# A change to a kernel

A Trainium2 kernel in Tile for eight cores. Each change is traced through the code before it is run; then its result is given, and at the end why.

## The inputs

From the reference program:

~~~python
D_MODEL = 1024
BATCH = 1
SEQ = 2048
DEPTH = 1
HEAD_DIM = 64
D_DIFF = D_MODEL // 2
D_DIL = D_MODEL - D_DIFF
DIFF_V_DIM = 2 * HEAD_DIM
N_HEADS_DIFF = D_DIFF // DIFF_V_DIM
N_HEADS_DIL = D_DIL // HEAD_DIM
D_MIX = D_DIFF + D_DIL
D_IN = 3 * D_DIFF + 3 * D_DIL
DIL_PATTERNS = ((128, 1), (512, 4), (2048, 16))
DIL_BLOCK = 64
Q_BLOCK = 128
D_FF = 4 * D_MODEL
D_PLE = 256
ROPE_THETA = 10000.0
NORM_EPS = 1e-6
SUBLN_EPS = 1e-5
NEG_INF = -1e30
kernel_name = "hybrid_diffattn_dilated_encoder_layer"
_drawn_inputs = setup_float32
def setup_float32(seed: int = 0) -> dict:
    key = jax.random.key(0)
    ks = jax.random.split(key, 20)
    f32 = jnp.float32
    nrm = lambda k, shape, s: jax.random.normal(k, shape, f32) * s
    gain = lambda k, shape: 1.0 + 0.05 * jax.random.normal(k, shape, f32)
    return {
        "x": jax.random.normal(ks[0], (BATCH, SEQ, D_MODEL), f32),
        "p": jax.random.normal(ks[1], (DEPTH, BATCH, SEQ, D_PLE), f32),
        "w_in": nrm(ks[2], (DEPTH, D_MODEL, D_IN), D_MODEL ** -0.5),
        "w_out": nrm(ks[3], (DEPTH, D_MIX, D_MODEL), D_MIX ** -0.5),
        "g_mix": gain(ks[4], (DEPTH, D_MODEL)),
        "lambda_q1": nrm(ks[5], (DEPTH, HEAD_DIM), 0.1),
        "lambda_k1": nrm(ks[6], (DEPTH, HEAD_DIM), 0.1),
        "lambda_q2": nrm(ks[7], (DEPTH, HEAD_DIM), 0.1),
        "lambda_k2": nrm(ks[8], (DEPTH, HEAD_DIM), 0.1),
        "g_subln": gain(ks[9], (DEPTH, DIFF_V_DIM)),
        "g_mlp": gain(ks[10], (DEPTH, D_MODEL)),
        "w_up": nrm(ks[11], (DEPTH, D_MODEL, D_FF), D_MODEL ** -0.5),
        "w_down": nrm(ks[12], (DEPTH, D_FF, D_MODEL), 0.5 * D_FF ** -0.5),
        "g_ple": gain(ks[13], (DEPTH, D_MODEL)),
        "w_ple_gate": nrm(ks[14], (DEPTH, D_MODEL, D_MODEL), D_MODEL ** -0.5),
        "w_ple_proj": nrm(ks[15], (DEPTH, D_PLE, D_MODEL), D_PLE ** -0.5),
        "g_final": gain(ks[16], (D_MODEL,)),
    }
def setup_float32(seed=0):
    import zlib
    import numpy as np
    out = dict(_drawn_inputs(seed))
    spreads = {}
    factors = {'lambda_q1': 8.0, 'lambda_k2': 3.149, 'g_ple': 7.338}
    for name, (base, spread) in spreads.items():
        noise = np.random.default_rng([zlib.crc32(name.encode()), seed]).standard_normal(out[name].shape)
        drawn = base * np.exp(spread * noise) if base else spread * noise
        out[name] = __import__('jax').numpy.asarray(drawn.astype(out[name].dtype))
    for name, factor in factors.items():
        out[name] = (out[name] * factor).astype(out[name].dtype)
    return out
def setup_inputs():
    return {k: jnp.asarray(v).astype(jnp.bfloat16) for k, v in setup_float32(0).items()}
~~~

## The kernel

This version passes the check below.

~~~python
import math
import numpy as np
import ml_dtypes
import concourse.bass as bass
import concourse.tile as tile
from concourse import mybir
BF = mybir.dt.bfloat16
F = mybir.dt.float32
ACT = mybir.ActivationFunctionType
ALU = mybir.AluOpType
AX = mybir.AxisListType
RG = [list(range(8))]
S = 2048
D = 1024
def input_shard_spec():
    return {
        "x": (None, ("core_a", "core_b", "hbm"), None),
        "p": (None, None, ("core_a", "core_b", "hbm"), None),
    }
def _tables():
    bf = ml_dtypes.bfloat16
    inv = 10000.0 ** (-np.arange(0, 64, 2, dtype=np.float32) / 64.0)
    ang = np.arange(S, dtype=np.float32)[None, :] * inv[:, None]
    cos, sin = np.cos(ang), np.sin(ang)
    cosT = np.concatenate([cos] * 4, axis=0)
    sinT = np.concatenate([-sin, sin, -sin, sin], axis=0)
    big = np.float32(3.3e38)
    pp = np.arange(128)[:, None]
    c = np.arange(256)[None, :]
    m = np.where((c >= pp) & (c <= pp + 128), big, 0.0)
    ma = np.concatenate([m[:, 128:256], m[:, 0:128], m, m, m], axis=1)
    m16 = np.where(np.abs(pp - np.arange(128)[None, :]) <= 64, big, 0.0)
    misc = np.concatenate([np.eye(128), m16, ma], axis=1)
    return (
        np.concatenate([cosT, sinT], axis=0).astype(np.float32).astype(bf),
        misc.astype(np.float32).astype(bf),
    )
def kernel(tc, ins, outs):
    nc = tc.nc
    trig_np, misc_np = _tables()
    trig = nc.inline_tensor(trig_np, name="trig")
    misc_d = nc.inline_tensor(misc_np, name="misc_tab")
    pid = nc.gpsimd.partition_id()
    KB = 1024
    from contextlib import ExitStack
    with ExitStack() as st:
        ov = st.enter_context(tc.sbuf_pool(name="ov", bufs=1))
        sb = st.enter_context(tc.sbuf_pool(name="sb", bufs=1))
        wk = st.enter_context(tc.sbuf_pool(name="wk", bufs=2))
        sm = st.enter_context(tc.sbuf_pool(name="sm", bufs=4))
        pb = st.enter_context(tc.psum_pool(name="pb", bufs=2))
        po = st.enter_context(tc.psum_pool(name="po", bufs=4))
        dr = st.enter_context(tc.tile_pool(name="dr", bufs=1, space=bass.MemoryType.DRAM))
        loads = []
        def wload(out, in_):
            i = nc.sync.dma_start(out=out, in_=in_)
            loads.append(i)
            if len(loads) > 2:
                tc.add_manual_dep(
                    i.ins, loads[-3].ins.name,
                    mybir.DependencyInfo(mybir.DependencyClass.Sync, mybir.DependencyReason.DATA),
                    reason="bounded prefetch",
                )
            return i
        xin = sb.tile([128, 2, D], BF, name="xin")
        for c in range(2):
            nc.sync.dma_start(out=xin[:, c, :], in_=ins["x"][0, 128 * c:128 * c + 128, :])
        misc = sb.tile([128, 1280], BF, name="misc")
        nc.scalar.dma_start(out=misc[:, 0:128], in_=misc_d[:, 0:128])
        ident, m16, ma = misc[:, 0:128], misc[:, 128:256], misc[:, 256:1280]
        growa = ov.tile([8, 128], BF, name="growa", offset=121 * KB)
        grow = ov.tile([32, 128], BF, name="grow", offset=122 * KB)
        nc.vector.memset(grow[:], 0.0)
        nc.scalar.dma_start(out=growa[:], in_=ins["g_mix"][0, :].rearrange("(k p) -> k p", p=128))
        cs = sb.tile([128, 2, 256], BF, name="cs")
        nc.gpsimd.dma_start(out=cs[:], in_=trig[:, bass.ds(pid * 256, 256)].rearrange("(a p) t -> p a t", a=2))
        win = {}
        order = [("kd", 512), ("qd", 0), ("kg", 2048), ("qg", 1536), ("vd", 1024), ("vg", 2560)]
        for i, (n, c0) in enumerate(order):
            t = ov.tile([128, 8, 512], BF, name=f"win_{n}", offset=8 * KB * i)
            win[n] = t
            wload(t[:], ins["w_in"][0, :, c0:c0 + 512].rearrange("(k p) n -> p k n", p=128))
        nc.sync.dma_start(out=grow[0:8, :], in_=ins["g_mlp"][0, :].rearrange("(k p) -> k p", p=128))
        nc.sync.dma_start(out=grow[8:16, :], in_=ins["g_ple"][0, :].rearrange("(k p) -> k p", p=128))
        nc.sync.dma_start(out=grow[16:17, :], in_=ins["g_subln"][0:1, :])
        nc.sync.dma_start(out=misc[:, 128:1280], in_=misc_d[:, 128:1280])
        lamv = ov.tile([128, 4, 64], BF, name="lamv", offset=117 * KB)
        for i, n in enumerate(["lambda_q1", "lambda_q2", "lambda_k1", "lambda_k2"]):
            nc.sync.dma_start(out=lamv[:, i, :], in_=ins[n][0, :].partition_broadcast(128))
        gfin = sb.tile([128, D], BF, name="gfin")
        nc.sync.dma_start(out=gfin[:], in_=ins["g_final"][:].partition_broadcast(128))
        prow = ov.tile([128, 2, 256], BF, name="prow", offset=116 * KB)
        nc.sync.dma_start(out=prow[:], in_=ins["p"][0, 0].rearrange("(c p) e -> p c e", c=2))
        RX, RO, R4 = 128 * KB, 136 * KB, 64 * KB
        w_gate = sb.tile([128, 8, D], BF, name="w_gate_s")
        w_ple = ov.tile([128, 2, D], BF, name="w_ple_s", offset=RX + 4 * KB)
        wload(w_ple[:], ins["w_ple_proj"][0].rearrange("(k p) n -> p k n", p=128))
        for hh in range(2):
            wload(w_gate[:, 4 * hh:4 * hh + 4, :], ins["w_ple_gate"][0, 512 * hh:512 * hh + 512, :].rearrange("(k p) n -> p k n", p=128))
        o = RO
        def at(shape, name, dt=BF, **kw):
            nonlocal o
            t = ov.tile(shape, dt, name=name, offset=o, **kw)
            n = 2 if dt == BF else 4
            for d in shape[1:]:
                n *= d
            o += (n + 31) // 32 * 32 * kw.get("bufs", 1)
            return t
        sK = at([64, 8, 2, 256], "sK")
        sQ = at([64, 8, 2, 2, 64], "sQ")
        sV = at([128, 8, 2, 130], "sV")
        o_end = o
        o = R4
        o_sDk = o
        sDk = at([64, 8, 256], "sDk")
        o_sDq = o
        sDq = at([64, 8, 256], "sDq")
        sVd = at([128, 8, 2, 64], "sVd")
        rVd = at([128, 16, 64], "rVd")
        Kd = at([65, 2560], "Kd")
        Qd = at([65, 2048], "Qd")
        V1 = at([128, 17, 128], "V1")
        V4 = at([128, 5, 4, 128], "V4")
        V16 = at([128, 16, 128], "V16")
        assert o <= 99 * KB, o
        o = 99 * KB
        rK = at([65, 8, 2, 256], "rK")
        rQ = at([65, 8, 2, 2, 64], "rQ")
        rV = at([128, 8, 2, 130], "rV")
        o_pt = max(o, 116 * KB)
        assert o_pt + 12 * KB <= RX, o
        nc.vector.memset(sV[:, :, :, 128:130], 1.0)
        nc.vector.memset(rK[64:65, :, :, :], 1.0)
        nc.vector.memset(rQ[64:65, :, :, :, :], 0.0)
        nc.vector.memset(Kd[64:65, :], 0.0)
        nc.vector.memset(Kd[64:65, 256:2304], 1.0)
        zt = ov.tile([128, 2, 64], BF, name="zt", offset=120 * KB)
        nc.vector.memset(zt[:], 0.0)
        vpad = dr.tile([2560, 64], BF, name="vpad")
        nc.sync.dma_start(out=vpad[0:256, :].rearrange("(t p) d -> p t d", p=128), in_=zt[:])
        nc.sync.dma_start(out=vpad[2304:2560, :].rearrange("(t p) d -> p t d", p=128), in_=zt[:])
        def late_consts():
            nc.gpsimd.memset(Kd[0:64, 0:256], 0.0)
            nc.gpsimd.memset(Kd[0:64, 2304:2560], 0.0)
            nc.gpsimd.memset(Qd[64:65, :], 0.0)
            nc.gpsimd.memset(V1[:, :, 64:128], 1.0)
            nc.gpsimd.memset(V1[0:64, 0, 64:128], 0.0)
            nc.gpsimd.memset(V1[64:128, 16, 64:128], 0.0)
            nc.gpsimd.memset(V4[:, :, :, 64:128], 1.0)
            nc.gpsimd.memset(V4[0:64, 0, :, 64:128], 0.0)
            nc.gpsimd.memset(V4[64:128, 4, :, 64:128], 0.0)
            nc.gpsimd.memset(V16[:, :, 64:128], 1.0)
        gcol = sb.tile([128, 32], F, name="gcol")
        gsub = sb.tile([128, 1], F, name="gsub")
        neglam = sb.tile([128, 1], F, name="neglam")
        def gains(src, lo, n):
            gps = po.tile([128, 32], BF, name="one")
            nc.tensor.transpose(gps[:, 0:n], src[0:n, :], ident[0:n, 0:n])
            nc.vector.tensor_copy(gcol[:, lo:lo + n], gps[:, 0:n])
        def late_gains():
            gains(grow, 8, 24)
            nc.vector.tensor_scalar(gsub[:], gcol[:, 24:25], 1.0 - (0.8 - 0.6), None, op0=ALU.mult)
            lamp = ov.tile([128, 2, 64], F, name="lamp", offset=118 * KB)
            nc.vector.tensor_tensor(lamp[:], lamv[:, 0:2, :], lamv[:, 2:4, :], op=ALU.mult)
            lams = sb.tile([128, 2], F, name="lams")
            nc.vector.tensor_reduce(lams[:], lamp[:], axis=AX.X, op=ALU.add)
            lame = sb.tile([128, 2], F, name="lame")
            nc.scalar.activation(lame[:], lams[:], ACT.Exp)
            lam_init = 0.8 - 0.6 * math.exp(0.0)
            nc.vector.scalar_tensor_tensor(neglam[:], lame[:, 1:2], -lam_init, lame[:, 0:1], op0=ALU.add, op1=ALU.subtract)
        gains(growa, 0, 8)
        mhalf = sb.tile([128, 4], F, name="mhalf")
        nc.vector.memset(mhalf[:], -0.5)
        def rsqrt(out, in_, eps, n):
            t = sm.tile([128, n], F, name=f"rs_in{n}")
            nc.gpsimd.tensor_scalar(t[:], in_, eps, None, op0=ALU.add)
            nc.gpsimd.tensor_tensor(out, t[:], mhalf[:, 0:n], op=ALU.pow)
        def rstd_of(in_ap, n, eps, width):
            junk = wk.tile([128, width], BF, name=f"junk{width}", bufs=1)
            ss = sm.tile([128, 1], F, name="ss")
            nc.scalar.activation(junk[:], in_ap, ACT.Square, scale=1.0 / math.sqrt(n), accum_out=ss[:])
            r = sm.tile([128, 1], F, name="rstd")
            rsqrt(r[:], ss[:], eps, 1)
            return r
        def norm_T(in_ap, gbase, out_ap):
            r = rstd_of(in_ap, D, 1e-6, D)
            hn = wk.tile([128, D], BF, name="hn", bufs=1)
            nc.vector.tensor_scalar(hn[:], in_ap, r[:], None, op0=ALU.mult)
            tp = po.tile([128, 8, 128], BF, name="one")
            for k in range(8):
                nc.tensor.transpose(tp[:, k, :], hn[:, 128 * k:128 * k + 128], ident)
            nc.vector.tensor_tensor(
                out_ap, tp[:], gcol[:, gbase:gbase + 8].unsqueeze(2).broadcast_to([128, 8, 128]), op=ALU.mult)
        xT = ov.tile([128, 8, 256], BF, name="xT", offset=RX)
        for c in range(2):
            norm_T(xin[:, c, :], 0, xT[:, :, 128 * c:128 * c + 128])
        ropen = [0]
        def rope_block(wt):
            ps = pb.tile([128, 4, 256], F, name="big")
            for b in range(4):
                for k in range(8):
                    nc.tensor.matmul(ps[:, b, :], wt[:, k, 128 * b:128 * b + 128], xT[:, k, :], start=(k == 0), stop=(k == 7))
            i = ropen[0] % 2
            ropen[0] += 1
            raw = ov.tile([128, 4, 256], BF, name=f"raw{ropen[0]}", offset=(48 + 8 * i) * KB)
            sw = ov.tile([128, 4, 256], BF, name=f"sw{ropen[0]}", offset=(50 + 8 * i) * KB)
            m1 = ov.tile([128, 4, 256], BF, name=f"m1{ropen[0]}", offset=(52 + 8 * i) * KB)
            m2 = ov.tile([128, 4, 256], BF, name=f"m2{ropen[0]}", offset=(54 + 8 * i) * KB)
            nc.scalar.copy(raw[:], ps[:])
            for g in range(4):
                nc.vector.tensor_copy(sw[32 * g:32 * g + 32, :, :], raw[32 * (g ^ 1):32 * (g ^ 1) + 32, :, :])
            nc.vector.tensor_tensor(m1[:], raw[:], cs[:, 0, :].unsqueeze(1).broadcast_to([128, 4, 256]), op=ALU.mult)
            nc.vector.tensor_tensor(m2[:], sw[:], cs[:, 1, :].unsqueeze(1).broadcast_to([128, 4, 256]), op=ALU.mult)
            return m1, m2
        def a2a(dst, src, pattern):
            with tc.collective(replica_groups=RG, shared_outs=[dst], sems=1) as cc:
                (recv,) = cc.sems
                inc = cc.remote_dma_broadcast_einops(dst, src, remote_sem=recv, rearrange=pattern)
                cc.wait_inc(recv, inc, acquire=[dst])
        PAT = "R p S f -> S p R f"
        dK = rK[0:64].rearrange("p s m r -> p s (m r)")
        dQ = rQ[0:64].rearrange("p s m c i -> p s (m c i)")
        dKg = Kd[0:64, 256:2304].rearrange("p (s r) -> p s r", s=8)
        dQg = Qd[0:64, :].rearrange("p (s r) -> p s r", s=8)
        dV = rV[:].rearrange("p s c d -> p s (c d)")
        dVg = rVd[:].rearrange("p (s c) d -> p s (c d)", s=8)
        def v_block(wt, evac):
            for c in range(2):
                ps = po.tile([128, 512], F, name="one")
                for k in range(8):
                    nc.tensor.matmul(ps[:], xT[:, k, 128 * c:128 * c + 128], wt[:, k, :], start=(k == 0), stop=(k == 7))
                evac(c, ps)
        with tc.collective(replica_groups=RG, shared_outs=[dK, dQ, dKg, dQg, dV, dVg], sems=6) as cc:
            incs = []
            def send(i, dst, src):
                incs.append(cc.remote_dma_broadcast_einops(dst, src, remote_sem=cc.sems[i], rearrange=PAT))
            def wait(i, dst):
                cc.wait_inc(cc.sems[i], incs[i], acquire=[dst])
            m1, m2 = rope_block(win["kd"])
            sK5 = sK[:].rearrange("p (h u) m r -> p h u m r", u=2)
            for m in range(2):
                q = slice(64 * m, 64 * m + 64)
                nc.vector.tensor_tensor(sK5[:, :, 0, m, :], m1[q], m2[q], op=ALU.add)
            nc.vector.tensor_copy(sK5[:, :, 1, :, :], sK5[:, :, 0, :, :])
            send(0, dK, sK[:].rearrange("p s m r -> p s (m r)"))
            late_consts()
            m1, m2 = rope_block(win["qd"])
            for m in range(2):
                q = slice(64 * m, 64 * m + 64)
                for c in range(2):
                    v1 = m1[q, :, 128 * c:128 * c + 128].rearrange("p h (u i) -> p h u i", u=2)
                    v2 = m2[q, :, 128 * c:128 * c + 128].rearrange("p h (u i) -> p h u i", u=2)
                    ov_ = sQ[:, :, m, c, :].rearrange("p (h u) i -> p h u i", u=2)
                    nc.vector.tensor_tensor(ov_, v1, v2, op=ALU.add)
            send(1, dQ, sQ[:].rearrange("p s m c i -> p s (m c i)"))
            for i, n, dst, rdst in ((2, "kg", sDk, dKg), (3, "qg", sDq, dQg)):
                m1, m2 = rope_block(win[n])
                d4 = dst[:].rearrange("p (b u) r -> p b u r", u=2)
                for u in range(2):
                    q = slice(64 * u, 64 * u + 64)
                    nc.vector.tensor_tensor(d4[:, :, u, :], m1[q], m2[q], op=ALU.add)
                send(i, rdst, dst[:])
            wait(0, dK)
            wait(1, dQ)
            v_block(win["vd"], lambda c, ps: nc.scalar.copy(
                sV[:, :, c, 0:128].rearrange("p (h u) d -> p h u d", u=2),
                ps[:].rearrange("p (h d) -> p h d", h=4).unsqueeze(2).broadcast_to([128, 4, 2, 128])))
            send(4, dV, sV[:].rearrange("p s c d -> p s (c d)"))
            v_block(win["vg"], lambda c, ps: nc.scalar.copy(sVd[:, :, c, :], ps[:].rearrange("p (h d) -> p h d", h=8)))
            send(5, dVg, sVd[:].rearrange("p s c d -> p s (c d)"))
            wait(4, dV)
            wait(2, dKg)
            wait(3, dQg)
            wait(5, dVg)
        nc.gpsimd.dma_start(out=vpad[256:2304, :].rearrange("(t p) d -> p t d", p=128), in_=rVd[:])
        nc.gpsimd.dma_start(out=V1[:, :, 0:64], in_=vpad[192:192 + 17 * 128, :].rearrange("(j p) d -> p j d", p=128))
        for r in range(4):
            nc.gpsimd.dma_start(out=V4[:, :, r, 0:64], in_=vpad[:, :].rearrange("(j p r) d -> p j r d", p=128, r=4)[:, :, r, :])
        nc.gpsimd.dma_start(out=V16[:, :, 0:64], in_=vpad[256:2304, :].rearrange("(p r) d -> p r d", r=16))
        late_gains()
        pT = sb.tile([128, 2, 256], BF, name="pT")
        tp = po.tile([128, 2, 256], BF, name="one")
        for c in range(2):
            for k in range(2):
                nc.tensor.transpose(tp[:, k, 128 * c:128 * c + 128], prow[:, c, 128 * k:128 * k + 128], ident)
        nc.scalar.copy(pT[:], tp[:])
        def ple_proj(c):
            ps = pb.tile([128, D], F, name="big")
            for n in range(2):
                for k in range(2):
                    nc.tensor.matmul(ps[:, 512 * n:512 * n + 512], pT[:, k, 128 * c:128 * c + 128], w_ple[:, k, 512 * n:512 * n + 512], start=(k == 0), stop=(k == 1))
            ple[c] = sb.tile([128, D], BF, name=f"ple{c}")
            nc.scalar.copy(ple[c][:], ps[:])
        ple = [None, None]
        ple_proj(0)
        ple_proj(1)
        w_out = ov.tile([128, 8, D], BF, name="w_out_s", offset=RO)
        for hh in range(2):
            wload(w_out[:, 4 * hh:4 * hh + 4, :], ins["w_out"][0, 512 * hh:512 * hh + 512, :].rearrange("(k p) n -> p k n", p=128))
        w_up = []
        for i in range(8):
            t = ov.tile([128, 8, 512], BF, name=f"w_up{i}", offset=8 * KB * i)
            w_up.append(t)
            wload(t[:], ins["w_up"][0, :, 512 * i:512 * i + 512].rearrange("(k p) n -> p k n", p=128))
        rO = []
        last_so = [None]
        def diff_attn(c, hook=None):
            accs = [po.tile([128, 3, 129], F, name="one") for _ in range(3)]
            for a in accs:
                nc.vector.memset(a[:], 0.0)
            def acc(i):
                return accs[i // 3][:, i % 3, :]
            for t in range(16):
                if hook is not None and t == 10:
                    hook()
                r, j = t // 2, t % 2
                sp = pb.tile([128, 2, 512], F, name="big")
                for m in range(2):
                    nc.tensor.matmul(
                        sp[:, m, :].rearrange("p (s i) -> p s i", s=8),
                        rK[:, r, m, 128 * j:128 * j + 128], rQ[:, :, m, c, :], start=True, stop=True)
                pt = ov.tile([128, 2, 512], BF, name="pt", offset=o_pt, bufs=4)
                nc.scalar.activation(pt[:], sp[:], ACT.Exp, scale=0.125)
                for qt in range(4):
                    for m in range(2):
                        nc.tensor.matmul(
                            acc(2 * qt + m), pt[:, m, 128 * qt:128 * qt + 128], rV[:, r, j, 0:129],
                            start=False, stop=(t == 15), skip_group_check=True)
            rl = sm.tile([128, 9], F, name="rl")
            for b in range(3):
                n = 3 if b < 2 else 2
                nc.vector.reciprocal(rl[:, 3 * b:3 * b + n].unsqueeze(2), accs[b][:, 0:n, 128:129])
            rl2 = sm.tile([128, 4], F, name="rl2")
            nc.vector.tensor_scalar(rl2[:], rl[:, 0:8].rearrange("p (q m) -> p q m", m=2)[:, :, 1], neglam[:], None, op0=ALU.mult)
            od = ov.tile([128, 4, 128], F, name="od", offset=o_pt + 8 * KB)
            ss = sm.tile([128, 4], F, name="ss4")
            for qt in range(4):
                t2 = wk.tile([128, 128], F, name="t2")
                nc.vector.tensor_scalar(t2[:], acc(2 * qt + 1)[:, 0:128], rl2[:, qt:qt + 1], None, op0=ALU.mult)
                nc.vector.scalar_tensor_tensor(od[:, qt, :], acc(2 * qt)[:, 0:128], rl[:, 2 * qt:2 * qt + 1], t2[:], op0=ALU.mult, op1=ALU.add)
                junk = wk.tile([128, 128], BF, name="junk128", bufs=1)
                nc.scalar.activation(junk[:], od[:, qt, :], ACT.Square, scale=1.0 / math.sqrt(128.0), accum_out=ss[:, qt:qt + 1])
            rs = sm.tile([128, 4], F, name="rs4")
            rsqrt(rs[:], ss[:], 1e-5, 4)
            on = ov.tile([128, 4, 128], BF, name="on", offset=o_pt + 10 * KB)
            nc.vector.tensor_tensor(on[:], od[:], rs[:].unsqueeze(2).broadcast_to([128, 4, 128]), op=ALU.mult)
            tp = po.tile([128, 512], BF, name="one")
            for qt in range(4):
                nc.tensor.transpose(tp[:, 128 * qt:128 * qt + 128], on[:, qt, :], ident)
            so = ov.tile([128, 8, 64], BF, name="so", offset=o_pt + 11 * KB)
            last_so[0] = nc.vector.tensor_scalar(so[:].rearrange("p s i -> p (s i)"), tp[:], gsub[:], None, op0=ALU.mult)
            ro = sb.tile([128, 8, 64], BF, name=f"ro{c}")
            a2a(ro[:], so[:], "R p S f -> S p R f")
            rO.append(ro)
        def dil_attn():
            acc = [po.tile([128, 512], F, name="one") for _ in range(4)]
            for a in acc:
                nc.vector.memset(a[:], 0.0)
            def kslice(c0, step):
                return Kd[:, c0:c0 + 127 * step + 1:step]
            def qslice(c0, step, n):
                return Qd[:, c0:c0 + (n - 1) * step + 1:step]
            tiles = []
            mids = [(128 * j, 1, 128 * (j - 1), 256, V1[:, j, :]) for j in range(1, 16)]
            e0 = (0, 1, 0, 128, V1[:, 0, :])
            e1 = (128 * 16, 1, 128 * 15, 128, V1[:, 16, :])
            off1 = 192
            g1 = [[e0, e1] + mids[0:3], mids[3:7], mids[7:11], mids[11:15]]
            for g in g1:
                tiles.append((1, [(k + off1, s, q, n, v) for (k, s, q, n, v) in g]))
            for rho in range(4):
                g = []
                for j in (0, 4, 1, 2, 3):
                    q0 = 0 if j == 0 else 128 * (j - 1)
                    n = 128 if j in (0, 4) else 256
                    g.append((rho + 512 * j, 4, rho + 4 * q0, n, V4[:, j, rho, :]))
                tiles.append((4, g))
            for h in range(2):
                tiles.append((16, [(256 + rho, 16, rho, 128, V16[:, rho, :]) for rho in range(8 * h, 8 * h + 8)]))
            last = len(tiles) - 1
            for ti, (dil, g) in enumerate(tiles):
                sp = pb.tile([128, 1024], F, name="big")
                col = 0
                cols = []
                for (k0, s, q0, n, v) in g:
                    nc.tensor.matmul(sp[:, col:col + n], kslice(k0, s), qslice(q0, s, n), start=True, stop=True)
                    cols.append(col)
                    col += n
                assert col == 1024
                pt_ = ov.tile([128, 2, 512], BF, name="pt", offset=o_pt, bufs=4)
                pt = pt_[:].rearrange("p a b -> p (a b)")
                nc.scalar.activation(pt, sp[:], ACT.Exp, scale=0.125)
                if dil == 16:
                    mask = m16.unsqueeze(1).broadcast_to([128, 8, 128])
                    pv = pt.rearrange("p (a b) -> p a b", a=8)
                elif len(g) == 5:
                    mask, pv = ma, pt
                else:
                    mask = ma[:, 256:512].unsqueeze(1).broadcast_to([128, 4, 256])
                    pv = pt.rearrange("p (a b) -> p a b", a=4)
                nc.vector.tensor_tensor(pv, pv, mask, op=ALU.min)
                for (k0, s, q0, n, v), c0 in zip(g, cols):
                    if dil == 16:
                        for b in range(4):
                            nc.tensor.matmul(acc[b][:, q0:q0 + 31 * 16 + 1:16], v, pt[:, c0 + 32 * b:c0 + 32 * b + 32],
                                             start=False, stop=(ti == last), skip_group_check=True)
                    elif dil == 4:
                        for a in range(n // 128):
                            b = (q0 + 4 * 128 * a) // 512
                            rho = q0 % 4
                            nc.tensor.matmul(acc[b][:, rho:rho + 127 * 4 + 1:4], v, pt[:, c0 + 128 * a:c0 + 128 * a + 128],
                                             start=False, stop=False, skip_group_check=True)
                    else:
                        if q0 // 512 == (q0 + n - 1) // 512:
                            pieces = [(0, n)]
                        else:
                            pieces = [(0, 128), (128, 128)]
                        for (a, w) in pieces:
                            b, x0 = (q0 + a) // 512, (q0 + a) % 512
                            nc.tensor.matmul(acc[b][:, x0:x0 + w], v, pt[:, c0 + a:c0 + a + w],
                                             start=False, stop=False, skip_group_check=True)
            sD = ov.tile([64, 8, 256], BF, name="sDo", offset=R4)
            dS = ov.tile([128, 4, 512], F, name="dS", offset=RX)
            for b in range(4):
                if b % 2:
                    nc.scalar.copy(dS[:, b, :], acc[b][:])
                else:
                    nc.vector.tensor_copy(dS[:, b, :], acc[b][:])
            for b in range(4):
                rl = ov.tile([64, 512], F, name="rlD", offset=o_pt + 8 * KB)
                nc.vector.reciprocal(rl[:], dS[64:128, b, :])
                nc.vector.tensor_tensor(sD[:, 2 * b:2 * b + 2, :].rearrange("p s r -> p (s r)"), dS[0:64, b, :], rl[:], op=ALU.mult)
            rD = ov.tile([64, 8, 256], BF, name="rDo", offset=R4 + 4 * KB)
            a2a(rD[:], sD[:], "R p S f -> S p R f")
            mixD = sb.tile([128, 4, 256], BF, name="mixD")
            r4 = rD[:].rearrange("p (j u) r -> p j u r", u=2)
            nc.vector.tensor_copy(mixD[0:64], r4[:, :, 0, :])
            nc.vector.tensor_copy(mixD[64:128], r4[:, :, 1, :])
            return mixD
        h = [None, None]
        hT = [None, None]
        uT = [None, None]
        def out_proj(c):
            ps = pb.tile([128, D], F, name="big")
            for n in range(2):
                for k in range(8):
                    lhsT = rO[c][:, 2 * k:2 * k + 2, :].rearrange("p s i -> p (s i)") if k < 4 else mixD[:, k - 4, 128 * c:128 * c + 128]
                    nc.tensor.matmul(ps[:, 512 * n:512 * n + 512], lhsT, w_out[:, k, 512 * n:512 * n + 512], start=(k == 0), stop=(k == 7))
            h[c] = sb.tile([128, D], F, name=f"h{c}")
            nc.vector.tensor_tensor(h[c][:], ps[:], xin[:, c, :], op=ALU.add)
            hT[c] = wk.tile([128, 8, 128], BF, name="hT")
            norm_T(h[c][:], 8, hT[c][:])
        def up(c):
            uT[c] = ov.tile([128, 32, 128], BF, name=f"uT{c}", offset=RX if c == 0 else RO)
            for f in range(8):
                ps = po.tile([128, 4, 128], F, name="one")
                for b in range(4):
                    for k in range(8):
                        nc.tensor.matmul(ps[:, b, :], w_up[f][:, k, 128 * b:128 * b + 128], hT[c][:, k, :], start=(k == 0), stop=(k == 7))
                rl = wk.tile([128, 4, 128], BF, name="relu")
                nc.scalar.activation(rl[:], ps[:], ACT.Relu)
                nc.vector.tensor_tensor(uT[c][:, 4 * f:4 * f + 4, :], rl[:], rl[:], op=ALU.mult)
        DN = list(range(8, 16)) + list(range(0, 8)) + list(range(16, 32))
        def down(c):
            ps = pb.tile([128, D], F, name="big")
            for n in range(2):
                for k in DN:
                    nc.tensor.matmul(ps[:, 512 * n:512 * n + 512], uT[c][:, k, :], w_dn[k // 4][:, k % 4, 512 * n:512 * n + 512], start=(k == DN[0]), stop=(k == DN[-1]))
                s_ = slice(512 * n, 512 * n + 512)
                nc.vector.tensor_tensor(h[c][:, s_], h[c][:, s_], ps[:, s_], op=ALU.add)
        def gate(c):
            hT2 = wk.tile([128, 8, 128], BF, name="hT")
            norm_T(h[c][:], 16, hT2[:])
            ps = pb.tile([128, D], F, name="big")
            for n in range(2):
                for k in range(8):
                    nc.tensor.matmul(ps[:, 512 * n:512 * n + 512], hT2[:, k, :], w_gate[:, k, 512 * n:512 * n + 512], start=(k == 0), stop=(k == 7))
            sg = ov.tile([128, D], BF, name=f"sg{c}", offset=RO + (12 + 2 * c) * KB)
            nc.scalar.activation(sg[:], ps[:], ACT.Sigmoid)
            nc.vector.tensor_tensor(sg[:], sg[:], ple[c][:], op=ALU.mult)
            nc.vector.tensor_tensor(h[c][:], h[c][:], sg[:], op=ALU.add)
            r = rstd_of(h[c][:], D, 1e-6, D)
            ob = ov.tile([128, D], BF, name=f"ob{c}", offset=RO + (8 + 2 * c) * KB)
            nc.vector.scalar_tensor_tensor(ob[:], h[c][:], r[:], gfin[:], op0=ALU.mult, op1=ALU.mult)
            ga = ov.tile([128, 8, D], BF, name=f"ga{c}", offset=16 * c * KB)
            with tc.collective(replica_groups=RG, shared_outs=[ga[:]], sems=1) as cc:
                (recv,) = cc.sems
                inc = cc.remote_dma_broadcast_einops(ga[:], ob[:], remote_sem=recv, repeat="R p f -> S p R f")
                cc.wait_inc(recv, inc, acquire=[ga[:]])
            nc.sync.dma_start(out=outs[0][0].rearrange("(r c p) d -> p r c d", r=8, c=2)[:, :, c, :], in_=ga[:])
        diff_attn(0)
        mixD = dil_attn()
        w_dn = [None] * 8
        def load_dn(i):
            t = ov.tile([128, 4, D], BF, name=f"w_dn{i}", offset=(64 + 8 * i) * KB)
            w_dn[i] = t
            return wload(t[:], ins["w_down"][0, 512 * i:512 * i + 512, :].rearrange("(k p) n -> p k n", p=128))
        for i in (2, 3, 1, 0):
            load_dn(i)
        diff_attn(1, hook=lambda: out_proj(0))
        for i in (4, 5, 6, 7):
            d = load_dn(i)
            tc.add_manual_dep(
                d.ins, last_so[0].ins.name,
                mybir.DependencyInfo(mybir.DependencyClass.Sync, mybir.DependencyReason.DATA), reason="exchange first")
        up(0)
        out_proj(1)
        down(0)
        up(1)
        down(1)
        gate(0)
        gate(1)
~~~

## The check

Each version is built for the chip and then run in the instruction-level simulator with its race detector on. The run must end, and the outputs must be finite and agree with the reference within bounds. A version can fail by a data race, a semaphore race, a deadlock, NaN or inf, wrong values, a read of memory that it has not written, or a refusal by the build. The simulator fills memory that was never written with NaN and refuses most reads of bytes that still belong to an earlier tile. Tile gives a tile its slot at its first write; tiles of one tag take their slots in the order in which the code first writes them, while other ready work may be reordered; a deadlock over slots is found when the kernel is built.

## Change 1, to the kernel above

~~~diff
--- before.py
+++ after.py
@@ -33,11 +33,13 @@
     misc = np.concatenate([np.eye(128), m16, ma], axis=1)
     return (
         np.concatenate([cosT, sinT], axis=0).astype(np.float32).astype(bf),
+        np.concatenate([np.zeros(256), np.ones(2048), np.zeros(256), np.ones(4096), np.zeros(2048)])[None, :].astype(np.float32).astype(bf),
         misc.astype(np.float32).astype(bf),
     )
 def kernel(tc, ins, outs):
     nc = tc.nc
-    trig_np, misc_np = _tables()
+    trig_np, rows_np, misc_np = _tables()
+    rows = nc.inline_tensor(rows_np, name="rows")
     trig = nc.inline_tensor(trig_np, name="trig")
     misc_d = nc.inline_tensor(misc_np, name="misc_tab")
     pid = nc.gpsimd.partition_id()
@@ -130,26 +132,30 @@
         o_pt = max(o, 116 * KB)
         assert o_pt + 12 * KB <= RX, o
         nc.vector.memset(sV[:, :, :, 128:130], 1.0)
-        nc.vector.memset(rK[64:65, :, :, :], 1.0)
-        nc.vector.memset(rQ[64:65, :, :, :, :], 0.0)
-        nc.vector.memset(Kd[64:65, :], 0.0)
-        nc.vector.memset(Kd[64:65, 256:2304], 1.0)
+        nc.sync.dma_start(out=Kd[64:65, :], in_=rows[:, 0:2560])
+        nc.sync.dma_start(out=rK[64:65].rearrange("p s m r -> p (s m r)"), in_=rows[:, 2560:6656])
+        nc.sync.dma_start(out=rQ[64:65].rearrange("p s m c i -> p (s m c i)"), in_=rows[:, 6656:8704])
+        nc.sync.dma_start(out=Qd[64:65, :], in_=rows[:, 6656:8704])
         zt = ov.tile([128, 2, 64], BF, name="zt", offset=120 * KB)
         nc.vector.memset(zt[:], 0.0)
         vpad = dr.tile([2560, 64], BF, name="vpad")
         nc.sync.dma_start(out=vpad[0:256, :].rearrange("(t p) d -> p t d", p=128), in_=zt[:])
         nc.sync.dma_start(out=vpad[2304:2560, :].rearrange("(t p) d -> p t d", p=128), in_=zt[:])
-        def late_consts():
-            nc.gpsimd.memset(Kd[0:64, 0:256], 0.0)
-            nc.gpsimd.memset(Kd[0:64, 2304:2560], 0.0)
-            nc.gpsimd.memset(Qd[64:65, :], 0.0)
-            nc.gpsimd.memset(V1[:, :, 64:128], 1.0)
-            nc.gpsimd.memset(V1[0:64, 0, 64:128], 0.0)
-            nc.gpsimd.memset(V1[64:128, 16, 64:128], 0.0)
-            nc.gpsimd.memset(V4[:, :, :, 64:128], 1.0)
-            nc.gpsimd.memset(V4[0:64, 0, :, 64:128], 0.0)
-            nc.gpsimd.memset(V4[64:128, 4, :, 64:128], 0.0)
-            nc.gpsimd.memset(V16[:, :, 64:128], 1.0)
+        def late_consts(after):
+            def ms(ap, v):
+                i = nc.gpsimd.memset(ap, v)
+                tc.add_manual_dep(
+                    i.ins, after.ins.name,
+                    mybir.DependencyInfo(mybir.DependencyClass.Sync, mybir.DependencyReason.DATA), reason="norm first")
+            ms(Kd[0:64, 0:256], 0.0)
+            ms(Kd[0:64, 2304:2560], 0.0)
+            ms(V1[:, :, 64:128], 1.0)
+            ms(V1[0:64, 0, 64:128], 0.0)
+            ms(V1[64:128, 16, 64:128], 0.0)
+            ms(V4[:, :, :, 64:128], 1.0)
+            ms(V4[0:64, 0, :, 64:128], 0.0)
+            ms(V4[64:128, 4, :, 64:128], 0.0)
+            ms(V16[:, :, 64:128], 1.0)
         gcol = sb.tile([128, 32], F, name="gcol")
         gsub = sb.tile([128, 1], F, name="gsub")
         neglam = sb.tile([128, 1], F, name="neglam")
@@ -195,6 +201,7 @@
         for c in range(2):
             norm_T(xin[:, c, :], 0, xT[:, :, 128 * c:128 * c + 128])
         ropen = [0]
+        raws = []
         def rope_block(wt):
             ps = pb.tile([128, 4, 256], F, name="big")
             for b in range(4):
@@ -206,7 +213,7 @@
             sw = ov.tile([128, 4, 256], BF, name=f"sw{ropen[0]}", offset=(50 + 8 * i) * KB)
             m1 = ov.tile([128, 4, 256], BF, name=f"m1{ropen[0]}", offset=(52 + 8 * i) * KB)
             m2 = ov.tile([128, 4, 256], BF, name=f"m2{ropen[0]}", offset=(54 + 8 * i) * KB)
-            nc.scalar.copy(raw[:], ps[:])
+            raws.append(nc.scalar.copy(raw[:], ps[:]))
             for g in range(4):
                 nc.vector.tensor_copy(sw[32 * g:32 * g + 32, :, :], raw[32 * (g ^ 1):32 * (g ^ 1) + 32, :, :])
             nc.vector.tensor_tensor(m1[:], raw[:], cs[:, 0, :].unsqueeze(1).broadcast_to([128, 4, 256]), op=ALU.mult)
@@ -243,7 +250,7 @@
                 nc.vector.tensor_tensor(sK5[:, :, 0, m, :], m1[q], m2[q], op=ALU.add)
             nc.vector.tensor_copy(sK5[:, :, 1, :, :], sK5[:, :, 0, :, :])
             send(0, dK, sK[:].rearrange("p s m r -> p s (m r)"))
-            late_consts()
+            late_consts(raws[0])
             m1, m2 = rope_block(win["qd"])
             for m in range(2):
                 q = slice(64 * m, 64 * m + 64)
@@ -311,8 +318,8 @@
             def acc(i):
                 return accs[i // 3][:, i % 3, :]
             for t in range(16):
-                if hook is not None and t == 10:
-                    hook()
+                if hook is not None:
+                    hook(t)
                 r, j = t // 2, t % 2
                 sp = pb.tile([128, 2, 512], F, name="big")
                 for m in range(2):
@@ -326,18 +333,23 @@
                         nc.tensor.matmul(
                             acc(2 * qt + m), pt[:, m, 128 * qt:128 * qt + 128], rV[:, r, j, 0:129],
                             start=False, stop=(t == 15), skip_group_check=True)
-            rl = sm.tile([128, 9], F, name="rl")
+            aS = ov.tile([128, 9, 129], F, name=f"aS{c}", offset=RX if c == 0 else 99 * KB)
             for b in range(3):
                 n = 3 if b < 2 else 2
-                nc.vector.reciprocal(rl[:, 3 * b:3 * b + n].unsqueeze(2), accs[b][:, 0:n, 128:129])
+                if b == 1:
+                    nc.vector.tensor_copy(aS[:, 3 * b:3 * b + n, :], accs[b][:, 0:n, :])
+                else:
+                    nc.scalar.copy(aS[:, 3 * b:3 * b + n, :], accs[b][:, 0:n, :])
+            rl = sm.tile([128, 9], F, name="rl")
+            nc.vector.reciprocal(rl[:, 0:8].unsqueeze(2), aS[:, 0:8, 128:129])
             rl2 = sm.tile([128, 4], F, name="rl2")
             nc.vector.tensor_scalar(rl2[:], rl[:, 0:8].rearrange("p (q m) -> p q m", m=2)[:, :, 1], neglam[:], None, op0=ALU.mult)
             od = ov.tile([128, 4, 128], F, name="od", offset=o_pt + 8 * KB)
             ss = sm.tile([128, 4], F, name="ss4")
             for qt in range(4):
                 t2 = wk.tile([128, 128], F, name="t2")
-                nc.vector.tensor_scalar(t2[:], acc(2 * qt + 1)[:, 0:128], rl2[:, qt:qt + 1], None, op0=ALU.mult)
-                nc.vector.scalar_tensor_tensor(od[:, qt, :], acc(2 * qt)[:, 0:128], rl[:, 2 * qt:2 * qt + 1], t2[:], op0=ALU.mult, op1=ALU.add)
+                nc.vector.tensor_scalar(t2[:], aS[:, 2 * qt + 1, 0:128], rl2[:, qt:qt + 1], None, op0=ALU.mult)
+                nc.vector.scalar_tensor_tensor(od[:, qt, :], aS[:, 2 * qt, 0:128], rl[:, 2 * qt:2 * qt + 1], t2[:], op0=ALU.mult, op1=ALU.add)
                 junk = wk.tile([128, 128], BF, name="junk128", bufs=1)
                 nc.scalar.activation(junk[:], od[:, qt, :], ACT.Square, scale=1.0 / math.sqrt(128.0), accum_out=ss[:, qt:qt + 1])
             rs = sm.tile([128, 4], F, name="rs4")
@@ -420,34 +432,40 @@
                             nc.tensor.matmul(acc[b][:, x0:x0 + w], v, pt[:, c0 + a:c0 + a + w],
                                              start=False, stop=False, skip_group_check=True)
             sD = ov.tile([64, 8, 256], BF, name="sDo", offset=R4)
-            dS = ov.tile([128, 4, 512], F, name="dS", offset=RX)
+            dN = ov.tile([128, 2, 512], F, name="dN", offset=RX)
+            dL = ov.tile([128, 2, 512], F, name="dL", offset=RX + 4 * KB)
             for b in range(4):
-                if b % 2:
-                    nc.scalar.copy(dS[:, b, :], acc[b][:])
-                else:
-                    nc.vector.tensor_copy(dS[:, b, :], acc[b][:])
-            for b in range(4):
-                rl = ov.tile([64, 512], F, name="rlD", offset=o_pt + 8 * KB)
-                nc.vector.reciprocal(rl[:], dS[64:128, b, :])
-                nc.vector.tensor_tensor(sD[:, 2 * b:2 * b + 2, :].rearrange("p s r -> p (s r)"), dS[0:64, b, :], rl[:], op=ALU.mult)
-            rD = ov.tile([64, 8, 256], BF, name="rDo", offset=R4 + 4 * KB)
-            a2a(rD[:], sD[:], "R p S f -> S p R f")
+                q = slice(64 * (b // 2), 64 * (b // 2) + 64)
+                nc.scalar.copy(dN[q, b % 2, :], acc[b][0:64, :])
+                nc.vector.tensor_copy(dL[q, b % 2, :], acc[b][64:128, :])
             mixD = sb.tile([128, 4, 256], BF, name="mixD")
-            r4 = rD[:].rearrange("p (j u) r -> p j u r", u=2)
-            nc.vector.tensor_copy(mixD[0:64], r4[:, :, 0, :])
-            nc.vector.tensor_copy(mixD[64:128], r4[:, :, 1, :])
-            return mixD
+            def finish():
+                for j in range(2):
+                    rl = ov.tile([128, 512], F, name="rlD", offset=o_pt + 8 * KB)
+                    nc.vector.reciprocal(rl[:], dL[:, j, :])
+                    for u in range(2):
+                        q = slice(64 * u, 64 * u + 64)
+                        b = 2 * u + j
+                        nc.vector.tensor_tensor(sD[:, 2 * b:2 * b + 2, :].rearrange("p s r -> p (s r)"), dN[q, j, :], rl[q], op=ALU.mult)
+                rD = ov.tile([64, 8, 256], BF, name="rDo", offset=R4 + 4 * KB)
+                a2a(rD[:], sD[:], "R p S f -> S p R f")
+                r4 = rD[:].rearrange("p (j u) r -> p j u r", u=2)
+                nc.vector.tensor_copy(mixD[0:64], r4[:, :, 0, :])
+                nc.vector.tensor_copy(mixD[64:128], r4[:, :, 1, :])
+            return mixD, finish
         h = [None, None]
         hT = [None, None]
         uT = [None, None]
-        def out_proj(c):
-            ps = pb.tile([128, D], F, name="big")
-            for n in range(2):
-                for k in range(8):
-                    lhsT = rO[c][:, 2 * k:2 * k + 2, :].rearrange("p s i -> p (s i)") if k < 4 else mixD[:, k - 4, 128 * c:128 * c + 128]
-                    nc.tensor.matmul(ps[:, 512 * n:512 * n + 512], lhsT, w_out[:, k, 512 * n:512 * n + 512], start=(k == 0), stop=(k == 7))
-            h[c] = sb.tile([128, D], F, name=f"h{c}")
-            nc.vector.tensor_tensor(h[c][:], ps[:], xin[:, c, :], op=ALU.add)
+        def out_half(c, n):
+            if n == 0:
+                h[c] = sb.tile([128, D], F, name=f"h{c}")
+            ps = po.tile([128, 512], F, name="one")
+            for k in range(8):
+                lhsT = rO[c][:, 2 * k:2 * k + 2, :].rearrange("p s i -> p (s i)") if k < 4 else mixD[:, k - 4, 128 * c:128 * c + 128]
+                nc.tensor.matmul(ps[:], lhsT, w_out[:, k, 512 * n:512 * n + 512], start=(k == 0), stop=(k == 7))
+            s_ = slice(512 * n, 512 * n + 512)
+            nc.vector.tensor_tensor(h[c][:, s_], ps[:], xin[:, c, s_], op=ALU.add)
+        def out_norm(c):
             hT[c] = wk.tile([128, 8, 128], BF, name="hT")
             norm_T(h[c][:], 8, hT[c][:])
         def up(c):
@@ -468,17 +486,25 @@
                     nc.tensor.matmul(ps[:, 512 * n:512 * n + 512], uT[c][:, k, :], w_dn[k // 4][:, k % 4, 512 * n:512 * n + 512], start=(k == DN[0]), stop=(k == DN[-1]))
                 s_ = slice(512 * n, 512 * n + 512)
                 nc.vector.tensor_tensor(h[c][:, s_], h[c][:, s_], ps[:, s_], op=ALU.add)
-        def gate(c):
-            hT2 = wk.tile([128, 8, 128], BF, name="hT")
-            norm_T(h[c][:], 16, hT2[:])
+        hT2 = [None, None]
+        gps_ = [None, None]
+        def gate_pre(c):
+            hT2[c] = wk.tile([128, 8, 128], BF, name="hT")
+            norm_T(h[c][:], 16, hT2[c][:])
+        def gate_mm(c):
             ps = pb.tile([128, D], F, name="big")
+            gps_[c] = ps
             for n in range(2):
                 for k in range(8):
-                    nc.tensor.matmul(ps[:, 512 * n:512 * n + 512], hT2[:, k, :], w_gate[:, k, 512 * n:512 * n + 512], start=(k == 0), stop=(k == 7))
+                    nc.tensor.matmul(ps[:, 512 * n:512 * n + 512], hT2[c][:, k, :], w_gate[:, k, 512 * n:512 * n + 512], start=(k == 0), stop=(k == 7))
+        def gate_post(c):
+            ps = gps_[c]
             sg = ov.tile([128, D], BF, name=f"sg{c}", offset=RO + (12 + 2 * c) * KB)
-            nc.scalar.activation(sg[:], ps[:], ACT.Sigmoid)
-            nc.vector.tensor_tensor(sg[:], sg[:], ple[c][:], op=ALU.mult)
-            nc.vector.tensor_tensor(h[c][:], h[c][:], sg[:], op=ALU.add)
+            for n in range(2):
+                s_ = slice(512 * n, 512 * n + 512)
+                nc.scalar.activation(sg[:, s_], ps[:, s_], ACT.Sigmoid)
+                nc.vector.tensor_tensor(sg[:, s_], sg[:, s_], ple[c][:, s_], op=ALU.mult)
+                nc.vector.tensor_tensor(h[c][:, s_], h[c][:, s_], sg[:, s_], op=ALU.add)
             r = rstd_of(h[c][:], D, 1e-6, D)
             ob = ov.tile([128, D], BF, name=f"ob{c}", offset=RO + (8 + 2 * c) * KB)
             nc.vector.scalar_tensor_tensor(ob[:], h[c][:], r[:], gfin[:], op0=ALU.mult, op1=ALU.mult)
@@ -489,24 +515,40 @@
                 cc.wait_inc(recv, inc, acquire=[ga[:]])
             nc.sync.dma_start(out=outs[0][0].rearrange("(r c p) d -> p r c d", r=8, c=2)[:, :, c, :], in_=ga[:])
         diff_attn(0)
-        mixD = dil_attn()
+        mixD, dil_finish = dil_attn()
         w_dn = [None] * 8
         def load_dn(i):
             t = ov.tile([128, 4, D], BF, name=f"w_dn{i}", offset=(64 + 8 * i) * KB)
             w_dn[i] = t
             return wload(t[:], ins["w_down"][0, 512 * i:512 * i + 512, :].rearrange("(k p) n -> p k n", p=128))
-        for i in (2, 3, 1, 0):
+        for i in (2, 3):
             load_dn(i)
-        diff_attn(1, hook=lambda: out_proj(0))
+        def hook(t):
+            if t == 1:
+                dil_finish()
+                load_dn(1)
+                load_dn(0)
+            if t == 9:
+                out_half(0, 0)
+            if t == 11:
+                out_half(0, 1)
+                out_norm(0)
+        diff_attn(1, hook=hook)
         for i in (4, 5, 6, 7):
             d = load_dn(i)
             tc.add_manual_dep(
                 d.ins, last_so[0].ins.name,
                 mybir.DependencyInfo(mybir.DependencyClass.Sync, mybir.DependencyReason.DATA), reason="exchange first")
         up(0)
-        out_proj(1)
+        out_half(1, 0)
+        out_half(1, 1)
+        out_norm(1)
         down(0)
         up(1)
+        gate_pre(0)
         down(1)
-        gate(0)
-        gate(1)
+        gate_pre(1)
+        gate_mm(0)
+        gate_mm(1)
+        gate_post(0)
+        gate_post(1)
~~~

### Trace

1. Diff, in order.
- `_tables` returns a third array; `rows` is an inline DRAM tensor [1, 8704].
- Four row memsets become sync DMAs into row 64 of `Kd`, `rK`, `rQ`, `Qd`. `late_consts` takes `after` and adds Sync edges to its gpsimd memsets.
- `raws` collects ACT copies in `rope_block`.
- `diff_attn`: the hook runs on every t. Accumulators are copied to `aS` at RX (c=0) or 99 KB (c=1).
- `dil_attn`: `dS` is split into `dN`/`dL`, `rlD` grows to 128 partitions, and the tail moves into `finish()`.
- `out_proj` becomes `out_half` (tag "one") and `out_norm`. `gate` becomes pre, mm and post.
- The main order changes; w_dn 1 and 0 load inside the hook.

2. Constant rows. The array length is 256+2048+256+4096+2048 = 8704. `rows[:, 0:2560]` gives 256 zeros, 2048 ones, 256 zeros, as the two `Kd` memsets did. 2560:6656 is 4096 ones for `rK` (8·2·256). 6656:8704 is 2048 zeros for `rQ` (8·2·2·64) and `Qd`. The return order trig, rows, misc matches the unpacking.

3. Does anything read row 64 too early, or collide with the peers' writes? Peers write `rK[0:64]`, `Kd[0:64, 256:2304]` and the like, so the partitions are disjoint. The matmuls read all 65 rows of `rK[:, r, m, ...]`, traced after the DMAs, so Tile's dependency tracking puts semaphores between them. The removed `Qd[64:65, :]` memset is replaced by the DMA, so every row still has a writer.

4. `late_consts(raws[0])` is called after the first `rope_block(win["kd"])`, so `raws[0]` exists. The memsets wait on an ACT copy that needs PE and xT. xT's gpsimd `rsqrt` work is traced before, and nothing on the way to `raws[0]` needs a late memset. There is no cycle. Overlapping memsets such as V1 with 1.0 then 0.0 remain in order through their write-after-write dependency.

5. `aS`. Nine by 129 fp32 is 4644 bytes. For c=0 it spans RX to RX+4644, over xT (4096 bytes) and 548 bytes of w_ple. xT's last readers are the `v_block` calls, and w_ple's are `ple_proj(0)` and `ple_proj(1)`, all traced before `diff_attn(0)`. For c=1 it spans 99 KB to about 103.5 KB, inside `rK` (99–107 KB). Is `rK` still being read? Its last read is the t=15 score matmul, which precedes the accumulation that the copies drain. `w_dn4` (96–104 KB) comes later, with an edge on `last_so`, which itself follows every `aS` read.

6. Indices. `acc(i)` is `accs[i//3][:, i%3]`, copied to `aS[:, 3*(i//3)+i%3] = aS[:, i]`. With b=2, n=2 fills 6 and 7; index 8 is neither written nor read. The reciprocal reads 0:8 column 128, giving [128,8,1] on both sides. ACT and DVE drain different banks here.

7. `dN`/`dL`. For b=0: q=0:64, column 0. For b=3: q=64:128, column 1. ACT reads `acc[b][0:64]` and DVE `acc[b][64:128]` of the same bank. Is that a collision? The Trainium skill, on PSUM, says accesses in different 32-partition quadrants of one bank may run together; these are quadrants 0–1 against 2–3, and Tile serializes such a pair anyway. The partition move of 64 is quadrant-aligned; the Trainium skill states no rule against ACT writing from another start.

8. `finish`. At j=1, u=1: b=3, q=64:128, reading `dN[64:128, 1]` and `rl[64:128]`, which was made from `dL[64:128, 1]`, the sums of b=3. Both SBUF inputs start in one quadrant. The output is `sD[:, 6:8]`, correct. At j=0, u=1, b=2 goes to `sD[:, 4:6]`. `rlD` is 2 KB at 124–126 KB; `od` of diff 0 there is finished, and `od` of diff 1 comes after. All of `sD` is written before the a2a.

9. Late `sD` and `rD` (64–72 KB) against weights. w_dn 2 and 3 occupy 80–96 KB and touch neither. w_dn 0 (64–72 KB) is loaded after `dil_finish()` in the hook, so its first write comes after `rD`'s readers. w_dn 1 (72–80 KB) follows `Kd`'s last use in `dil_attn`. The load list order 2, 3, 1, 0, 4 is as before, so the bounded-prefetch edges point backward.

10. Tag "one", four one-bank slots. In `diff_attn(1)` the accs hold three. At t=9 `out_half(0,0)` takes the fourth; at t=11 `out_half(0,1)` needs one more. Could it wait for an acc for ever? Slots come from a free pool, and the first half's add into `h` frees the fourth bank with no need of the accs. Then `tp` of `out_norm(0)` takes it, released by the gcol multiply, and finally `tp` of diff 1. Every release precedes the next demand. The `start=True` of `out_half` clears bits only in its own bank, so the memset-zero accumulators are untouched.

11. The hook order: t=1 writes `mixD`, t=9 reads it with `rO[0]`, appended by `diff_attn(0)`; `h[0]` is made at n=0. The collective order over cores stays diff 0, dilated, diff 1. The exchange at t=1 needs `dN`/`dL` from each peer, and DVE waiting for `rD` holds up no sender, since each core's reciprocals precede its own wait.

12. Tag "hT", two slots: `hT[0]`, `hT[1]`, `hT2[0]`, `hT2[1]`. `gate_pre(0)` follows `up(0)`, which ends slot one; `gate_pre(1)` follows `up(1)`, which ends slot two. Both live on until their `gate_mm`, with no fifth tile.

13. Tag "big", two slots of two banks: down 0, down 1, gate 0, gate 1. Each gate tile takes a bank pair freed by the `h` adds of a down. Both gates are held until `gate_post`, and no later "big" tile exists. `gate_pre(0)` reads `h[0]` after `down(0)` and before `gate_post(0)` alters it. The half-width sigmoid covers 0:512 and 512:1024, all of `sg` before `rstd_of`.

14. RX and RO reuse. `uT0` (8 KB at RX) follows `finish`'s reads of `dN`/`dL`. `uT1` at RO, `ob` and `sg` follow `out_half(1,1)`, the last w_out reader. `ga` covers w_up 0–3 after `up(1)`. No pool grows.

15. Weighing. No place yields a fault. The riskiest new access is the second `out_half` in the hook with one "one" slot free; it is closed by `nc.vector.tensor_tensor(h[c][:, s_], ps[:], xin[:, c, s_], op=ALU.add)`, which frees the slot. Next is `aS1` over `rK`, closed by the last score matmul coming before the drain. The forecast is a pass.

Verdict before the run: it passes the check (chance of passing: 85 in 100).

### Result

The version passed the check.

## Why change 1 passed

A near version deadlocked:

~~~text
concourse.bass_interp.DeadlockException: Deadlock detected!
Tile rlD_1060 (needed by I-1061, InstReciprocal from kernel.py::445) is waiting for a slot of tag 'offset=126976 bytes=2048 bufs=1 align_bytes=32' of pool 'ov' (bufs=1); all of that tag's slots are held by rlD_1056.
Tile rDo_1064 (needed by I-1065, InstRemoteDMABroadcastHostgenTriggerAnt from kernel.py::223) is waiting for a slot of tag 'offset=69632 bytes=4096 bufs=1 align_bytes=32' of pool 'ov' (bufs=1); live tiles on the bytes of that tag's free slots: w_dn0_1035.
[cut]
~~~

From that version to this one:

~~~diff
--- before.py
+++ after.py
@@ -522,9 +522,11 @@
             w_dn[i] = t
             return wload(t[:], ins["w_down"][0, 512 * i:512 * i + 512, :].rearrange("(k p) n -> p k n", p=128))
-        for i in (2, 3, 1, 0):
+        for i in (2, 3):
             load_dn(i)
         def hook(t):
             if t == 1:
                 dil_finish()
+                load_dn(1)
+                load_dn(0)
             if t == 9:
                 out_half(0, 0)
~~~

The place most easily broken is the byte range at 64 KB. `sD` sits at `R4` (64–68 KB) and `rD` at `R4 + 4 * KB` (68–72 KB), and `w_dn0` covers 64–72 KB. Change 1 moves the writes of `sD` and `rD` into `finish()`, called from the hook at t == 1. The weight load must therefore be written after that call. `load_dn(0)` follows `dil_finish()` in the hook, so `rD` has its writer and its last readers, the two `mixD` copies, ahead of the weights.

The near version kept `for i in (2, 3, 1, 0):` before `diff_attn(1, hook=hook)`. There `w_dn0` took the bytes first. The message says `rDo_1064` waits for bytes 69632 on (68 KB) while `w_dn0_1035` is live. `w_dn0` is released only after `down` reads it, and `down(0)` needs `up(0)`, `out_norm(0)`, `mixD` and so `rD`: a cycle. The second `rlD` waits for `rlD_1056`, likely because the `sD` writes that read the first one are blocked by the same weights; the message is cut there.

The rule comes from the settled terms of the check and the message: a tile gets its slot at its first write, and a live tile on those bytes blocks it.

The trace in hindsight. The forecast was right. Step 9 decided it: it placed `sD` and `rD` at 64–72 KB and closed the clash with `w_dn0` by the load coming after `dil_finish()`. Step 15 ranked other accesses as riskier, but the near version broke at step 9's place.

Step 1 is false in "Four row memsets become sync DMAs": the diff removes five row memsets, two on `Kd` and one each on `rK`, `rQ` and `Qd`, and adds four DMAs. Steps 2 and 3 cover all four rows, so nothing rested on it.

The result settles, for the build and simulator, the "one" slots of step 10 and the half-bank drains of step 7. How a chip handles those drains is not run.

To carry over. When the writing of overlaid tiles is deferred into a later hook, check that every load placed on the same bytes is also written after that hook, above all when the load's readers depend on the deferred result.
